# A change to a kernel

A Trainium2 kernel in Tile. Each change is traced through the code before it is run; then its result is given, and at the end why.

## The inputs

From the reference program:

~~~python
D_MODEL = 2048
BATCH = 1
SEQ = 512
DEPTH = 1
HEAD_DIM = 128
N_MIX_HEADS = D_MODEL // HEAD_DIM
A_HEADS = N_MIX_HEADS // 4
B_HEADS = (N_MIX_HEADS - A_HEADS) // 2
C_HEADS = N_MIX_HEADS - A_HEADS - B_HEADS
A_DK = HEAD_DIM
A_DV = HEAD_DIM
A_W = A_HEADS * A_DK
B_W = B_HEADS * HEAD_DIM
C_W = C_HEADS * HEAD_DIM
MIX_W = A_W + B_W + C_W
IN_SPLITS = [A_W, A_W, A_W, A_W, B_W, B_W, B_W, B_HEADS, C_W, C_W, C_W]
IN_COLS = sum(IN_SPLITS)
A_CHUNK = 64
B_Q_BLOCK = 128
C_BLOCK = 256
C_TOPK = 3
C_Q_BLOCK = 64
D_FF = 5632
CONV_W = 3
PLE_DIM = 256
EPS = 1e-6
TINY = 1e-30
NEG = -1e30
kernel_name = "hymba_style_hgrn2_fox_moba_hybrid"
_drawn_inputs = setup_inputs
def setup_inputs(seed: int = 0) -> dict:
    key = jax.random.key(seed)
    ks = jax.random.split(key, 21)
    f32 = jnp.float32
    def nrm(k, shape, scale):
        return jax.random.normal(k, shape, f32) * scale
    return {
        "x": nrm(ks[0], (BATCH, SEQ, D_MODEL), 1.0),
        "p": nrm(ks[1], (DEPTH, BATCH, SEQ, PLE_DIM), 1.0),
        "attn_norm": 1.0 + nrm(ks[2], (DEPTH, D_MODEL), 0.02),
        "w_in": nrm(ks[3], (DEPTH, D_MODEL, IN_COLS), D_MODEL ** -0.5),
        "fox_bf": nrm(ks[4], (DEPTH, B_HEADS), 0.1),
        "lb_logits": nrm(ks[5], (DEPTH, A_W), 0.1),
        "hgrn_onorm": 1.0 + nrm(ks[6], (DEPTH, A_DV), 0.02),
        "fox_qnorm": 1.0 + nrm(ks[7], (DEPTH, HEAD_DIM), 0.02),
        "fox_knorm": 1.0 + nrm(ks[8], (DEPTH, HEAD_DIM), 0.02),
        "moba_qnorm": 1.0 + nrm(ks[9], (DEPTH, HEAD_DIM), 0.02),
        "moba_knorm": 1.0 + nrm(ks[10], (DEPTH, HEAD_DIM), 0.02),
        "w_out": nrm(ks[11], (DEPTH, MIX_W, D_MODEL), MIX_W ** -0.5),
        "ffn_norm": 1.0 + nrm(ks[12], (DEPTH, D_MODEL), 0.02),
        "w_gate": nrm(ks[13], (DEPTH, D_MODEL, D_FF), D_MODEL ** -0.5),
        "w_up": nrm(ks[14], (DEPTH, D_MODEL, D_FF), D_MODEL ** -0.5),
        "conv_w": nrm(ks[15], (DEPTH, CONV_W, D_FF), CONV_W ** -0.5),
        "conv_b": nrm(ks[16], (DEPTH, D_FF), 0.01),
        "w_down": nrm(ks[17], (DEPTH, D_FF, D_MODEL), D_FF ** -0.5),
        "ple_norm": 1.0 + nrm(ks[18], (DEPTH, D_MODEL), 0.02),
        "w_ple_gate": nrm(ks[19], (DEPTH, D_MODEL, D_MODEL), D_MODEL ** -0.5),
        "w_ple_proj": nrm(ks[20], (DEPTH, PLE_DIM, D_MODEL), PLE_DIM ** -0.5),
    }
def setup_inputs(seed=0):
    import zlib
    import numpy as np
    out = dict(_drawn_inputs(seed))
    spreads = {}
    factors = {'attn_norm': 4.015,
     'fox_bf': 4.382,
     'hgrn_onorm': 8.0,
     'fox_qnorm': 8.0,
     'fox_knorm': 8.0,
     'moba_qnorm': 8.0,
     'moba_knorm': 8.0,
     'ffn_norm': 11.855,
     'conv_b': 32.2,
     'ple_norm': 200.0,
     'p': 8.0,
     'w_ple_gate': 8.0,
     'w_ple_proj': 8.0}
    for name, (base, spread) in spreads.items():
        noise = np.random.default_rng([zlib.crc32(name.encode()), seed]).standard_normal(out[name].shape)
        drawn = base * np.exp(spread * noise) if base else spread * noise
        out[name] = __import__('jax').numpy.asarray(drawn.astype(out[name].dtype))
    for name, factor in factors.items():
        out[name] = (out[name] * factor).astype(out[name].dtype)
    return out
~~~

## The kernel

This version passes the check below. Parts that the changes do not touch are left out, as marked.

~~~python
import math
from contextlib import ExitStack
import concourse.bass as bass
import concourse.tile as tile
from concourse import mybir
from concourse._compat import with_exitstack
from concourse.masks import make_identity
F32 = mybir.dt.float32
F32R = mybir.dt.float32r
I32 = mybir.dt.int32
AF = mybir.ActivationFunctionType
ALU = mybir.AluOpType
AX = mybir.AxisListType
P = 128
T = 512
NT = T // P
D = 2048
KT = D // P
NB = 512
A_H, B_H, C_H = 4, 6, 6
D_FF = 5632
NJ = D_FF // NB
PLE = 256
EPS = 1e-6
TINY = 1e-30
NEG = -1e30
QSCALE = 128 ** -0.5
AQ, AFC, AI, AG = 0, 512, 1024, 1536
BQ, BK, BV, BF_ = 2048, 2816, 3584, 4352
# ... lines 30 to 42 stand in the diff
    ctx: ExitStack,
    tc: tile.TileContext,
    x, p, attn_norm, w_in, fox_bf, lb_logits, hgrn_onorm, fox_qnorm, fox_knorm,
    moba_qnorm, moba_knorm, w_out, ffn_norm, w_gate, w_up, conv_w, conv_b, w_down,
    ple_norm, w_ple_gate, w_ple_proj, out,
):
    nc = tc.nc
    PE, ACT, DVE, POOL, SP = nc.tensor, nc.scalar, nc.vector, nc.gpsimd, nc.sync
    x, p, out = x[0], p[0, 0], out[0]
# ... lines 52 to 65 stand in the diff
        return f"{s}_{uid[0]}"
    def page(s="pg", dt=F32):
        return pages.tile([P, NB], dt, tag="pg", name=name(s))
    def small(s="sm"):
        return spool.tile([P, 16], F32, tag="sm", name=name(s))
    def const(shape, s, dt=F32):
        return cpool.tile(shape, dt, tag=s, name=s)
    def mbank():
        return mpsum.tile([P, NB], F32, tag="m", name=name("m"))
    ident = const([P, P], "ident")
    make_identity(nc, ident)
    ones = const([P, P], "ones")
    POOL.memset(ones, 1.0)
    neghalf = const([P, 16], "neghalf")
    POOL.memset(neghalf, -0.5)
    warm = const([P, 1], "warm")
    def rsqrt(y, a, n):
        t = small("nt")
        POOL.tensor_tensor(y[:, :n], a[:, :n], neghalf[:, :n], op=ALU.pow)
        POOL.tensor_tensor(t[:, :n], y[:, :n], y[:, :n], op=ALU.mult)
        POOL.tensor_tensor(t[:, :n], t[:, :n], a[:, :n], op=ALU.mult)
        POOL.tensor_scalar(t[:, :n], t[:, :n], -0.5, 1.5, op0=ALU.mult, op1=ALU.add)
        POOL.tensor_tensor(y[:, :n], y[:, :n], t[:, :n], op=ALU.mult)
    groups = []
    bg = []
    later = []
    def tick():
        for g in list(bg):
            try:
                next(g)
            except StopIteration:
                bg.remove(g)
    def after(gen):
        def g():
            yield
            yield from gen
        bg.append(g())
    def drain(*gens):
        for g in gens:
            while g in bg:
                try:
                    next(g)
# ... lines 108 to 197 stand in the diff
            tick()
    def rows_to_columns(parts, t):
        n = sum(r for _, r in parts)
        raw = page("rows")
        POOL.memset(raw[:, :P], 0.0)
        o = 0
        for ap, r in parts:
            SP.dma_start(raw[o : o + r, :P], ap)
            o += r
        for _ in range(10):
            yield
        ps = mbank()
        PE.transpose(ps[:, :P], raw[:, :P], ident)
        yield
        DVE.tensor_copy(t, ps[:, :n])
        yield
    def rows(ap, r):
        return ap.rearrange("o (r c) -> (o r) c", c=P) if r > 1 else ap
    xp = [[None] * 4 for _ in range(4)]
    xk = [None] * 4
    def load_xk(kt):
        xk[kt] = page("x").rearrange("p (t c) -> p t c", t=4)
        SP.dma_start(xk[kt], x[:, kt * P : kt * P + P].rearrange("(t p) c -> p t c", p=P))
    def load_x(c):
        for t in range(NT):
            xp[t][c] = page("x")
            SP.dma_start(xp[t][c], x[t * P : t * P + P, c * NB : c * NB + NB])
    g_attn = const([P, KT], "g_attn")
    gains = const([P, 41], "gains")
    def load_g_attn():
        load_xk(0)
        raw = page("ga")
# ... lines 230 to 232 left out
        ps = mbank()
# ... lines 234 to 247 left out
    g_ffn, g_ple, lbl = gains[:, 0:KT], gains[:, KT : 2 * KT], gains[:, 32:36]
    g_on, g_fq, g_fk, g_mq, g_mk = (gains[:, 36 + i : 37 + i] for i in range(5))
    state = {}
    class Act:
        def __init__(self, gain):
            self.gain = gain
            self.h, self.l = [None] * KT, [None] * KT
            self.ss = const([P, 4, 7], name("ss"))
            POOL.memset(self.ss, 0.0)
            self.rstd = const([P, 4], name("rstd"))
            self.rb = None
            self.done = 0
            self.stats = 0
        def get(self, kt):
            return self.h[kt], self.l[kt]
        def turn(self, kt, src):
            c, o = kt // 4, (kt % 4) * P
            ps = mbank()
            for t in range(NT):
                s = src[t][c][:, o : o + P] if c or src is not xp else xk[kt][:, t, :]
                PE.transpose(ps[:, t * P : t * P + P], s, ident)
            self.h[kt], self.l[kt] = page("ah", F32R), page("al", F32R)
            gk = self.gain[:, kt : kt + 1]
            ACT.activation(self.h[kt], ps, AF.Copy, scale=gk)
            DVE.scalar_tensor_tensor(
                self.l[kt], ps, gk, self.h[kt].bitcast(F32), op0=ALU.mult, op1=ALU.subtract
            )
            self.done += 1
        def stat(self, t, c, src):
            junk = page("junk")
            ACT.activation(junk, src[t][c], AF.Square, accum_out=self.ss[:, t, 3 + c : 4 + c])
        def finish(self):
            a = small("a")
            DVE.tensor_reduce(a[:, :4], self.ss, axis=AX.X, op=ALU.add)
            POOL.tensor_scalar(a[:, :4], a[:, :4], 1.0 / D, EPS, op0=ALU.mult, op1=ALU.add)
            rsqrt(self.rstd, a, 4)
            self.stats = 1
        def broadcast(self):
            dg = page("dg")
            for t in range(NT):
                DVE.tensor_scalar(dg[:, t * P : t * P + P], ident, self.rstd[:, t : t + 1], None, op0=ALU.mult)
            yield
            yield
# ... lines 291 to 297 stand in the diff
            for t in range(NT):
                self.stat(t, c, src)
                yield
        def turn_gen(self, src, c):
            yield
            for k in range(4):
                self.turn(4 * c + k, src)
                yield
        def finish_gen(self, rb):
            self.finish()
            yield
            if rb:
                yield from self.broadcast()
                yield
    aT, cT, eT = Act(g_attn), Act(g_ffn), Act(g_ple)
    def need_turned(act):
        def need(kts):
            while act.done <= kts[-1]:
                assert bg
                tick()
        return need
    lb, oml = const([P, A_H], "lb"), const([P, A_H], "oml")
    def lower_bounds():
# ... lines 321 to 323 left out
        DVE.tensor_tensor(e[:, :n], lbl, m[:, :n], op=ALU.subtract)
# ... lines 325 to 333 left out
    def level_masks():
        for h in (1, 2, 4, 8, 16, 32, 64):
            nb = 64 // h
# ... lines 337 to 347 left out
            key = len(lvl) % 2
            if key == 0:
                state["mi"] = pages.tile([P, NB], I32, tag="pg", name=name("mi"))
# ... lines 351 to 359 left out
        DVE.tensor_tensor(a_q[b], ps, aT.rb, op=ALU.mult)
# ... lines 361 to 363 left out
        DVE.tensor_tensor(z, ps, aT.rb, op=ALU.mult)
        ACT.activation(f, z, AF.Sigmoid)
        ACT.activation(k, z, AF.Sigmoid, scale=-1.0)
        DVE.tensor_scalar(f, f, oml[:, b : b + 1], lb[:, b : b + 1], op0=ALU.mult, op1=ALU.add)
        DVE.tensor_scalar(f, f, TINY, None, op0=ALU.max)
# ... lines 369 to 376 left out
    def hgrn(heads):
        for h in heads:
# ... lines 379 to 450 left out
            sq, st, rs = page("asq"), small("ast"), small("ars")
# ... lines 452 to 472 left out
    units = [
        dict(heads=[("C", 0), ("C", 1), ("B", 4), ("B", 5)]),
        dict(heads=[("B", 0), ("B", 1), ("B", 2), ("B", 3)]),
        dict(heads=[("C", 2), ("C", 3), ("C", 4), ("C", 5)]),
# ... lines 477 to 479 left out
        for kind, i in heads:
# ... lines 481 to 497 left out
        ACT.activation(a, a, AF.Exp, scale=-1.0)
        ACT.activation(a, a, AF.Ln, bias=1.0)
        DVE.tensor_scalar(m, z, 0.0, None, op0=ALU.min)
# ... lines 501 to 513 left out
        ps = mbank()
# ... lines 515 to 522 left out
        ps = mbank()
# ... lines 524 to 531 left out
        POOL.iota(di, pattern=[[1, NB]], base=-(NB - P), channel_multiplier=-1)
# ... lines 533 to 538 left out
    def evac_qk(u, key):
        def evac(b, ps):
            t = page("nat")
            ACT.copy(t, ps)
            u.setdefault(key, [None] * 4)[b] = t
            if b == 3:
                g = prep(u, key)
                u["prep" + key] = g
                bg.append(g)
        return evac
    def evac_v(u, lo, n, gates=False, last=True):
        def evac(b, ps):
            v = u.setdefault("v", [None] * 4)
            if v[b] is None:
                v[b] = (page("vh", F32R), page("vl", F32R))
            r = aT.rstd[:, b : b + 1]
            vh, vl = (t[:, lo : lo + n] for t in v[b])
            ACT.activation(vh, ps[:, :n], AF.Copy, scale=r)
            DVE.scalar_tensor_tensor(vl, ps[:, :n], r, vh.bitcast(F32), op0=ALU.mult, op1=ALU.subtract)
            if gates:
                DVE.scalar_tensor_tensor(
                    fox["z"][:, b, :], ps[:, n : n + B_H], aT.rstd[:, b : b + 1], fox["bf"],
                    op0=ALU.mult, op1=ALU.add,
                )
            if b == 3:
                if gates:
                    bg.append(fox_gates())
                if last:
                    u["vdone"] = True
        return evac
    def prep(u, key):
        nat = u[key]
        heads = u["heads"]
        st, c = small("qst"), small("qc")
# ... lines 573 to 579 left out
        rb = aT.rstd.unsqueeze(2).to_broadcast([P, 4, 4])
# ... lines 581 to 585 left out
        POOL.tensor_tensor(cv, cv, rb, op=ALU.mult)
# ... lines 587 to 596 left out
        for h in range(4):
# ... lines 598 to 602 left out
            kind = heads[h][0]
# ... lines 604 to 620 left out
    def attention(u):
        heads = u["heads"]
        tiles = [(h, i) for h in range(4) for i in range(NT)]
        S, Pt, Tp, pts, hv, pvs = {}, {}, {}, {}, {}, {}
        sums, parts = {}, {}
        def setup(h):
            kind, idx = heads[h]
# ... lines 628 to 637 left out
        def split(h):
            parts[h] = []
            for t in (u["qT"][h], u["kT"][h]):
                th, tl = page("th", F32R), page("tl", F32R)
                ACT.copy(th, t)
                DVE.tensor_tensor(tl, t, th.bitcast(F32), op=ALU.subtract)
                parts[h] += [th, tl]
        def gate(h):
            kind, idx = heads[h]
# ... lines 647 to 655 left out
        def bias(n):
            h, i = tiles[n]
            kind, idx = heads[h]
# ... lines 659 to 666 left out
            else:
                sl = 2.0 ** (-8.0 * (idx + 1) / C_H)
# ... lines 669 to 710 left out
        def turned(n):
# ... lines 712 to 715 left out
            src = Tp.pop(n)[:, : (i + 1) * P].rearrange("p (j t) -> p j t", t=P)
            ACT.copy(ph, src)
            DVE.tensor_tensor(pl, src, ph.bitcast(F32), op=ALU.subtract)
        def pv(h):
# ... lines 720 to 723 left out
            for j in range(NT):
                o = pvs[h][:, j * P :]
                vh, vl = (t[:, h * P : h * P + P] for t in u["v"][j])
# ... lines 727 to 729 left out
        def finish(h):
            kind, idx = heads[h]
            kt = (A_H if kind == "B" else A_H + B_H) + idx
# ... lines 733 to 743 left out
        for n in range(len(tiles) + 3):
# ... lines 745 to 760 left out
            if n < len(tiles):
# ... lines 762 to 764 left out
                if i == 3 and h < 3:
                    split(h + 1)
            if n >= 5 and (n - 5) % 4 == 0:
                yield from pv((n - 5) // 4)
            yield
    def split_mix(kts):
        for kt in kts:
            mixh[kt], mixl[kt] = page("mh", F32R), page("ml", F32R)
            ACT.copy(mixh[kt], mix[kt])
            DVE.tensor_tensor(mixl[kt], mix[kt], mixh[kt].bitcast(F32), op=ALU.subtract)
            mix[kt] = None
            yield
    hp = [[None] * 4 for _ in range(4)]
    def load_h(c):
        for t in range(NT):
            hp[t][c] = page("h")
            SP.dma_start(hp[t][c], x[t * P : t * P + P, c * NB : c * NB + NB])
            yield
    def evac_o1(c):
        def evac(b, ps):
            DVE.tensor_tensor(hp[b][c], ps, hp[b][c], op=ALU.add)
        return evac
    def evac_o2(c):
# ... lines 788 to 796 stand in the diff
            yield from act.finish_gen(rb)
    conv = {}
    gg = {}
    hid = {}
    def conv_constants():
        r = lambda ap: ap.rearrange("o (r c) -> (o r) c", c=P)
        n = D_FF // P
        conv["w01"], conv["w2b"] = const([P, 2 * n], "cw01"), const([P, 2 * n], "cw2b")
        yield from rows_to_columns([(r(conv_w[0][0:1]), n), (r(conv_w[0][1:2]), n)], conv["w01"])
        yield
        yield from rows_to_columns([(r(conv_w[0][2:3]), n), (r(conv_b), n)], conv["w2b"])
        yield
    def conv_col(k, ct):
        n = D_FF // P
# ... lines 811 to 855 stand in the diff
        pt = [page("p") for _ in range(2)]
        for t in range(NT):
            SP.dma_start(pt[t // 2][:, (t % 2) * PLE : (t % 2) * PLE + PLE], p[t * P : t * P + P, :])
        yield
        yield
        for k in range(2):
            ps = mbank()
            for t in range(NT):
                o = (t % 2) * PLE + k * P
                PE.transpose(ps[:, t * P : t * P + P], pt[t // 2][:, o : o + P], ident)
            ph[k], pl[k] = page("ph", F32R), page("pl", F32R)
# ... lines 867 to 877 stand in the diff
            m = NB // 2 if (b, c) == (3, 3) else NB
            for o in range(0, NB, m):
                s, sg = slice(o, o + m), page("sg")
                ACT.activation(sg[:, s], ps[:, s], AF.Sigmoid, scale=eT.rstd[:, b : b + 1])
                DVE.tensor_tensor(sg[:, s], sg[:, s], q[:, s], op=ALU.mult)
                DVE.tensor_tensor(sg[:, s], sg[:, s], hp[b][c][:, s], op=ALU.add)
                SP.dma_start(out[b * P : b * P + P, c * NB + o : c * NB + o + m], sg[:, s])
        return evac
    allk = list(range(KT))
    krow = lambda kt: kt * P
    need_a = need_turned(aT)
    def once(fn):
        done = []
        def need(kts):
            if not done:
                done.append(1)
                fn()
        return need
    first = [[0], [1], [2], [3], [4, 5], [6, 7], [8, 9, 10, 11], [12, 13, 14, 15]]
    groups.append(Group(2, w_in, krow, [(AI, NB)], aT.get, allk, evac_ai, need=need_a, kgs=first))
    groups.append(Group(1, w_in, krow, [(AQ, NB)], aT.get, allk, evac_aq))
    groups.append(Group(1, w_in, krow, [(AFC, NB)], aT.get, allk, evac_af))
    def evac_ag_last(b, ps):
        evac_ag(b, ps)
        if b == 3:
            state["ag"] = 1
    groups.append(Group(2, w_in, krow, [(AG, NB)], aT.get, allk, evac_ag_last))
    for n, u in enumerate(units):
        heads = u["heads"]
        need = None
        if n == 0:
            need = once(lambda: bg.extend([fox_constants(), moba_constants()]))
        if n == 2:
            vneed = once(lambda: (drain(*state["A"]), bg.append(split_mix([0, 1, 2, 3]))))
        groups.append(Group(2, w_in, krow, columns(heads, BQ, CQ), aT.get, allk, evac_qk(u, "q"), need=need))
        groups.append(Group(2, w_in, krow, columns(heads, BK, CK), aT.get, allk, evac_qk(u, "k")))
        if n == 0:
            groups.append(
                Group(2, w_in, krow, [(BV + 4 * P, 2 * P + B_H)], aT.get, allk, evac_v(u, 256, 256, True, False), kpg=8, kpc=4)
            )
            groups.append(Group(2, w_in, krow, [(CV, 2 * P)], aT.get, allk, evac_v(u, 0, 256), kpg=8, kpc=4))
        else:
            groups.append(
                Group(2, w_in, krow, columns(heads, BV, CV), aT.get, allk, evac_v(u, 0, NB), need=vneed if n == 2 else None)
            )
    units[1]["split"] = units[2]["split"] = True
    mk = lambda kt: (mixh[kt], mixl[kt])
    order1 = [0, 1, 2, 3, 8, 9, 10, 11, 4, 5, 6, 7]
    for c in range(4):
        def need(kts, c=c):
            if c == 0 and kts[0] == 0:
                drain(units[0]["attn"])
                bg.append(split_mix([8, 9, 10, 11]))
                bg.append(load_h(0))
            if c == 0 and kts[0] == 4:
                drain(units[1]["attn"])
            while c == 0 and mixh[kts[-1]] is None:
                tick()
            if c < 3 and kts[0] == 8:
# ... lines 937 to 967 stand in the diff
        load_xk(1)
        advance_dma(2)
        load_xk(2)
        advance_dma(3)
        load_xk(3)
        advance_split(1)
        aT.turn(0, xp)
        def stat_k(kt):
            sq = page("sq")
            ACT.activation(sq, xk[kt].rearrange("p t c -> p (t c)"), AF.Square)
            DVE.tensor_reduce(aT.ss[:, :, kt], sq.rearrange("p (t c) -> p t c", t=4), axis=AX.X, op=ALU.add)
        plan = {}
        def at(n, fn, *args):
            plan.setdefault(n, []).append((fn, args))
        for i in (1, 2, 3):
            at(4 * i - 3, aT.turn, i, xp)
            at(4 * i - 3, load_x, i)
        for i in range(4):
            at(12 + 2 * i, aT.turn, 4 + i, xp)
            at(13 + 2 * i, stat_k, i)
        for i in range(8):
            at(20 + i, aT.turn, 8 + i, xp)
        for i, n in enumerate((20, 21, 22, 23, 24, 24, 25, 25, 26, 26, 27, 27)):
            at(n, aT.stat, i % 4, 1 + i // 4, xp)
# ... lines 992 to 1005 left out
def kernel(**inputs):
# ... lines 1007 to 1013 left out
    for name in _INS:
        a = _np.ascontiguousarray(inputs[name])
        arrays[f"in_{name}_dram"] = a
        args.append(nc.dram_tensor(f"in_{name}_dram", a.shape, _mybir.dt.from_np(a.dtype), kind="ExternalInput").ap())
    for i, (shape, dtype) in enumerate(_OUTS):
        dt = _mybir.dt.from_np(_np.dtype(dtype))
        args.append(nc.dram_tensor(f"out_{i}_dram", shape, dt, kind="ExternalOutput").ap())
# ... lines 1021 to 1025 left out
~~~

## The check

Each version is built for the chip and then run in the instruction-level simulator with its race detector on. The run must end, and the outputs must be finite and agree with the reference within bounds. A version can fail by a data race, a semaphore race, a deadlock, NaN or inf, wrong values, a read of memory that it has not written, or a refusal by the build. The simulator fills memory that was never written with NaN and refuses most reads of bytes that still belong to an earlier tile. Tile gives a tile its slot at its first write; tiles of one tag take their slots in the order in which the code first writes them, while other ready work may be reordered; a deadlock over slots is found when the kernel is built.

## Change 1, to the kernel above

~~~diff
--- before.py
+++ after.py
@@ -30,13 +30,14 @@
 CQ, CK, CV = 4358, 5126, 5894
 CHUNK = 1056
 class Group:
-    def __init__(self, form, w, rows, cols, act, kts, evac, need=None, kpg=4, kpc=2, kgs=None):
+    def __init__(self, form, w, rows, cols, act, kts, evac, need=None, kpg=4, kpc=2, kgs=None, banks="gggg"):
         self.form, self.w, self.rows, self.cols, self.act = form, w, rows, cols, act
         self.n = sum(n for _, n in cols)
         self.evac = evac
         self.need = need
         self.kgs = kgs or [kts[i : i + kpg] for i in range(0, len(kts), kpg)]
         self.kpc = kpc
+        self.banks = banks
         self.ps = None
 @with_exitstack
 def hybrid_layer_kernel(
@@ -52,14 +53,21 @@
     w_in, w_out, w_gate, w_up = w_in[0], w_out[0], w_gate[0], w_up[0]
     w_down, w_ple_gate, w_ple_proj = w_down[0], w_ple_gate[0], w_ple_proj[0]
     wpool = ctx.enter_context(tc.tile_pool(name="wpool", bufs=4))
-    pages = ctx.enter_context(tc.tile_pool(name="pages", bufs=67))
+    pages = ctx.enter_context(tc.tile_pool(name="pages", bufs=69))
     cpool = ctx.enter_context(tc.tile_pool(name="cpool", bufs=1))
     spool = ctx.enter_context(tc.tile_pool(name="spool", bufs=40))
-    bpool = ctx.enter_context(tc.tile_pool(name="bpool", bufs=1))
     dpool = ctx.enter_context(tc.tile_pool(name="dpool", bufs=1, space=bass.MemoryType.DRAM))
     gpsum = ctx.enter_context(tc.tile_pool(name="gpsum", bufs=4, space=bass.MemoryType.PSUM))
     mpsum = ctx.enter_context(tc.tile_pool(name="mpsum", bufs=4, space=bass.MemoryType.PSUM))
+    bctx = ExitStack()
+    bpool = bctx.enter_context(tc.tile_pool(name="bpool", bufs=1))
     ctx.enter_context(tc.manual_schedule())
+    xp_ = {}
+    def open_xpool():
+        bctx.close()
+        xp_["p"] = ctx.enter_context(tc.tile_pool(name="xpool", bufs=2, reuse_waits="tile"))
+    def xtile(tag):
+        return xp_["p"].tile([P, 1024], F32, tag=tag, name=name(tag))
     uid = [0]
     def name(s):
         uid[0] += 1
@@ -108,90 +116,228 @@
                 except StopIteration:
                     bg.remove(g)
     chunks = []
-    wstate = {"dma": 0, "split": 0}
-    class Chunk:
-        pass
-    def chunk_dma(c):
-        g = c.g
-        c.raw = wpool.tile([P, CHUNK], F32, tag="raw", name=name("raw"), bufs=3)
-        v = c.raw[:, : c.nk * g.n].rearrange("p (k n) -> p k n", k=c.nk)
-        o = 0
-        r0 = g.rows(c.kts[0])
-        for c0, n in g.cols:
-            SP.dma_start(
-                v[:, :, o : o + n],
-                g.w[r0 : r0 + c.nk * P, c0 : c0 + n].rearrange("(k p) n -> p k n", p=P),
-            )
-            o += n
-    def chunk_split(c):
-        m = c.nk * c.g.n
+    wstate = {"dma": 0, "split": 0, "pre": 0, "raws": 0}
+    def raw_tile():
+        wstate["raws"] += 1
+        return wpool.tile([P, CHUNK], F32, tag="raw", name=name("raw"), bufs=3)
+    def split_into(c, src, m):
         c.h = wpool.tile([P, CHUNK], F32R, tag="wh", name=name("wh"), bufs=4)
         c.l = wpool.tile([P, CHUNK], F32R, tag="wl", name=name("wl"), bufs=4)
-        ACT.copy(c.h[:, :m], c.raw[:, :m])
-        DVE.tensor_tensor(c.l[:, :m], c.raw[:, :m], c.h[:, :m].bitcast(F32), op=ALU.subtract)
-        c.raw = None
-    def advance_dma(upto):
+        ACT.copy(c.h[:, :m], src)
+        DVE.tensor_tensor(c.l[:, :m], src, c.h[:, :m].bitcast(F32), op=ALU.subtract)
+    class Chunk:
+        raw_need = 1
+        look = 3
+        def __init__(self, g, kts):
+            self.g, self.kts, self.nk = g, kts, len(kts)
+        def dma(self):
+            g = self.g
+            self.raw = raw_tile()
+            v = self.raw[:, : self.nk * g.n].rearrange("p (k n) -> p k n", k=self.nk)
+            o = 0
+            r0 = g.rows(self.kts[0])
+            for c0, n in g.cols:
+                SP.dma_start(
+                    v[:, :, o : o + n],
+                    g.w[r0 : r0 + self.nk * P, c0 : c0 + n].rearrange("(k p) n -> p k n", p=P),
+                )
+                o += n
+        def pre(self):
+            pass
+        def split(self):
+            m = self.nk * self.g.n
+            split_into(self, self.raw[:, :m], m)
+            self.raw = None
+            wstate["raws"] -= 1
+    class Pair:
+        def __init__(self, w, ct, dst):
+            self.w, self.ct, self.dst = w, ct, dst
+        def block(self, t, r, c):
+            n0 = (self.ct + c) * P
+            v = self.w.rearrange("(m r p) n -> r p m n", r=2, p=P)[r]
+            SP.dma_start(t[:, :1024].rearrange("p (m n) -> p m n", m=8), v[:, :, n0 : n0 + P])
+    OPERAND = dict(P1="A11", P2="A12", P3="S4", P4="A22", P5="S1", P6="S2", P7="S3")
+    class Product:
+        look = 4
+        def __init__(self, pair, kind):
+            self.pair, self.kind = pair, kind
+            self.raw_need = 1 if kind in ("P1", "P5", "P2") else 0
+        def dma(self):
+            p_ = self.pair
+            if self.kind == "P1":
+                p_.b11 = raw_tile()
+                p_.block(p_.b11, 0, 0)
+            elif self.kind == "P5":
+                p_.b12 = raw_tile()
+                p_.block(p_.b12, 0, 1)
+            elif self.kind == "P6":
+                p_.b22 = xtile("b22")
+                p_.block(p_.b22, 1, 1)
+            elif self.kind == "P2":
+                p_.b21 = raw_tile()
+                p_.block(p_.b21, 1, 0)
+        def pre(self):
+            p_, n = self.pair, 1024
+            if self.kind == "P5":
+                p_.t1 = xtile("T")
+                DVE.tensor_tensor(p_.t1, p_.b12[:, :n], p_.b11[:, :n], op=ALU.subtract)
+                wstate["raws"] -= 1
+            elif self.kind == "P6":
+                p_.t2 = xtile("T")
+                DVE.tensor_tensor(p_.t2, p_.b22, p_.t1, op=ALU.subtract)
+            elif self.kind == "P7":
+                p_.t3 = xtile("T")
+                DVE.tensor_tensor(p_.t3, p_.b22, p_.b12[:, :n], op=ALU.subtract)
+                wstate["raws"] -= 1
+            elif self.kind == "P4":
+                DVE.tensor_tensor(p_.t2, p_.b21[:, :n], p_.t2, op=ALU.subtract)
+                wstate["raws"] -= 1
+        def split(self):
+            p_ = self.pair
+            src = dict(
+                P1=lambda: p_.b11, P2=lambda: p_.b21, P3=lambda: p_.b22, P4=lambda: p_.t2, P5=lambda: p_.t1,
+                P6=lambda: p_.t2, P7=lambda: p_.t3,
+            )[self.kind]()
+            split_into(self, src[:, :1024], 1024)
+    def advance_dma(upto, must=False):
         while wstate["dma"] < min(upto, len(chunks)):
-            chunk_dma(chunks[wstate["dma"]])
+            c = chunks[wstate["dma"]]
+            if wstate["raws"] + c.raw_need > 3:
+                assert not must
+                return
+            c.dma()
             wstate["dma"] += 1
     def advance_split(upto):
         while wstate["split"] < min(upto, len(chunks)):
-            advance_dma(wstate["split"] + 1)
-            chunk_split(chunks[wstate["split"]])
+            n = wstate["split"]
+            advance_dma(n + 1, True)
+            ahead = n + 2 if n + 1 < len(chunks) and isinstance(chunks[n + 1], Product) else n + 1
+            advance_dma(ahead, True)
+            while wstate["pre"] < min(ahead, len(chunks)):
+                chunks[wstate["pre"]].pre()
+                wstate["pre"] += 1
+            chunks[n].split()
             wstate["split"] += 1
-            advance_dma(wstate["split"] + 3)
+            advance_dma(n + 1 + chunks[n].look)
+    def run_group(g, i, kts, cs, nxt):
+        last = i == len(g.kgs) - 1
+        if g.need:
+            g.need(kts)
+        advance_split(cs[-1].i + 1)
+        nb = len(g.banks)
+        if i == 0:
+            g.ps = [None] * nb
+        for b in range(nb):
+            if b < len(nxt):
+                advance_split(nxt[b].i + 1)
+            if i == 0:
+                g.ps[b] = gpsum.tile([P, NB], F32, tag="g", name=name("g")) if g.banks[b] == "g" else mbank()
+            ps = g.ps[b]
+            n = min(g.n, NB)
+            cc, t = b // 4, b % 4
+            for c in cs:
+                vh = c.h[:, : c.nk * g.n].rearrange("p (k n) -> p k n", k=c.nk)
+                vl = c.l[:, : c.nk * g.n].rearrange("p (k n) -> p k n", k=c.nk)
+                for k, kt in enumerate(c.kts):
+                    ah, al = g.act(kt)
+                    st = i == 0 and kt == kts[0]
+                    sp = last and kt == kts[-1]
+                    if g.form == 1:
+                        wh, wl = vh[:, k, b * P : b * P + P], vl[:, k, b * P : b * P + P]
+                        PE.matmul(ps, wh, ah, start=st, stop=False)
+                        PE.matmul(ps, wh, al, start=False, stop=False)
+                        PE.matmul(ps, wl, ah, start=False, stop=sp)
+                    else:
+                        o = ps[:, :n]
+                        th, tl = ah[:, t * P : t * P + P], al[:, t * P : t * P + P]
+                        ch, cl = vh[:, k, cc * NB : cc * NB + n], vl[:, k, cc * NB : cc * NB + n]
+                        PE.matmul(o, th, ch, start=st, stop=False)
+                        PE.matmul(o, th, cl, start=False, stop=False)
+                        PE.matmul(o, tl, ch, start=False, stop=sp)
+            while later:
+                later.pop(0)()
+            if last:
+                later.append(lambda g=g, b=b, ps=ps: g.evac(b, ps))
+            tick()
+        if last:
+            g.ps = None
+    def run_product(c):
+        p_, kind = c.pair, c.kind
+        if c.need:
+            c.need()
+        advance_split(c.i + 3)
+        m = T // 2
+        if kind == "P1":
+            p_.x = gpsum.tile([P, NB], F32, tag="g", name=name("x"))
+        elif kind == "P2":
+            p_.y = mbank()
+        elif kind == "P5":
+            p_.z = mbank()
+        ps = dict(P1="x", P6="x", P7="x", P4="x", P2="y", P5="z", P3="z")[kind]
+        ps = getattr(p_, ps)[:, :m]
+        st, sp = kind in ("P1", "P2", "P5"), kind in ("P1", "P6", "P7", "P4", "P2", "P5", "P3")
+        vh = c.h[:, :1024].rearrange("p (k n) -> p k n", k=8)
+        vl = c.l[:, :1024].rearrange("p (k n) -> p k n", k=8)
+        for k in range(8):
+            ah, al = sop[OPERAND[kind], k]
+            PE.matmul(ps, vh[:, k, :], ah, start=st and k == 0, stop=False)
+            PE.matmul(ps, vh[:, k, :], al, start=False, stop=False)
+            PE.matmul(ps, vl[:, k, :], ah, start=False, stop=sp and k == 7)
+            if k == 3:
+                tick()
+        while later:
+            later.pop(0)()
+        later.append(lambda: evac_product(p_, kind))
+        tick()
+    def evac_product(p_, kind):
+        m = T // 2
+        x = p_.x[:, :m]
+        if kind == "P1":
+            p_.s = [page("ps") for _ in range(2)]
+            p_.u = [page("pu") for _ in range(2)]
+            p_.s1, p_.s2, p_.s3 = p_.s[0][:, :m], p_.s[0][:, m:], p_.s[1][:, :m]
+            ACT.copy(p_.s1, x)
+        elif kind == "P6":
+            ACT.copy(p_.s2, x)
+        elif kind == "P2":
+            DVE.tensor_tensor(p_.u[0][:, :m], p_.y[:, :m], p_.s1, op=ALU.add)
+        elif kind == "P7":
+            ACT.copy(p_.s3, x)
+            DVE.tensor_tensor(p_.u[1][:, m:], p_.z[:, :m], p_.s3, op=ALU.add)
+        elif kind == "P4":
+            ACT.copy(p_.u[0][:, m:], x)
+        elif kind == "P3":
+            DVE.tensor_tensor(p_.u[1][:, :m], p_.z[:, :m], p_.s2, op=ALU.add)
+            bg.append(store_pair(p_))
+    def store_pair(p_):
+        for c in range(2):
+            yield
+            yield
+            SP.dma_start(p_.dst(p_.ct + c), p_.u[c])
+    sop = {}
     def run_groups(on_start=None):
         flat = []
         for g in groups:
+            if isinstance(g, Product):
+                g.i = len(chunks)
+                chunks.append(g)
+                flat.append((g, 0, None, [g]))
+                continue
             for i, kts in enumerate(g.kgs):
                 cs = []
                 for a in range(0, len(kts), g.kpc):
-                    c = Chunk()
-                    c.g, c.kts, c.nk = g, kts[a : a + g.kpc], len(kts[a : a + g.kpc])
+                    c = Chunk(g, kts[a : a + g.kpc])
                     c.i = len(chunks)
                     chunks.append(c)
                     cs.append(c)
                 flat.append((g, i, kts, cs))
         on_start()
         for n, (g, i, kts, cs) in enumerate(flat):
-            last = i == len(g.kgs) - 1
-            if g.need:
-                g.need(kts)
-            advance_split(cs[-1].i + 1)
             nxt = flat[n + 1][3] if n + 1 < len(flat) else []
-            if i == 0:
-                g.ps = [None] * 4
-            for b in range(4):
-                if b < len(nxt):
-                    advance_split(nxt[b].i + 1)
-                if i == 0:
-                    g.ps[b] = gpsum.tile([P, NB], F32, tag="g", name=name("g"))
-                ps = g.ps[b]
-                for c in cs:
-                    vh = c.h[:, : c.nk * g.n].rearrange("p (k n) -> p k n", k=c.nk)
-                    vl = c.l[:, : c.nk * g.n].rearrange("p (k n) -> p k n", k=c.nk)
-                    for k, kt in enumerate(c.kts):
-                        ah, al = g.act(kt)
-                        st = i == 0 and kt == kts[0]
-                        sp = last and kt == kts[-1]
-                        if g.form == 1:
-                            wh, wl = vh[:, k, b * P : b * P + P], vl[:, k, b * P : b * P + P]
-                            PE.matmul(ps, wh, ah, start=st, stop=False)
-                            PE.matmul(ps, wh, al, start=False, stop=False)
-                            PE.matmul(ps, wl, ah, start=False, stop=sp)
-                        else:
-                            o = ps[:, : g.n]
-                            th, tl = ah[:, b * P : b * P + P], al[:, b * P : b * P + P]
-                            PE.matmul(o, th, vh[:, k, :], start=st, stop=False)
-                            PE.matmul(o, th, vl[:, k, :], start=False, stop=False)
-                            PE.matmul(o, tl, vh[:, k, :], start=False, stop=sp)
-                while later:
-                    later.pop(0)()
-                if last:
-                    later.append(lambda g=g, b=b, ps=ps: g.evac(b, ps))
-                tick()
-            if last:
-                g.ps = None
+            if isinstance(g, Product):
+                run_product(g)
+            else:
+                run_group(g, i, kts, cs, nxt)
         while later:
             later.pop(0)()
         while bg:
@@ -291,7 +437,7 @@
             ps = mbank()
             for t in range(NT):
                 PE.matmul(ps[:, t * P : t * P + P], ones, dg[:, t * P : t * P + P], start=True, stop=True)
-            self.rb = page("rb")
+            self.rb = page("rb") if self is aT else const([P, NB], "rb")
             yield
             DVE.tensor_copy(self.rb, ps)
         def stat_gen(self, src, c):
@@ -788,9 +934,68 @@
         def evac(b, ps):
             DVE.tensor_tensor(hp[b][c], ps, hp[b][c], op=ALU.add)
             if b == 3:
-                bg.append(cT.turn_gen(hp, c))
-                bg.append(stats_then(cT, c, True))
+                bg.append(operands(c))
         return evac
+    hd = {}
+    def operands(c):
+        yield
+        m = T // 2
+        at = [xtile("T").rearrange("p (i t) -> p i t", i=2) for _ in range(2)]
+        for k in range(4):
+            kt = 4 * c + k
+            ps = mbank()
+            for t in range(NT):
+                PE.transpose(ps[:, t * P : t * P + P], hp[t][c][:, k * P : k * P + P], ident)
+            ACT.activation(at[k % 2][:, k // 2, :], ps, AF.Copy, scale=g_ffn[:, kt : kt + 1])
+            yield
+        a11, a21 = at[0][:, :, :m], at[0][:, :, m:]
+        a12, a22 = at[1][:, :, :m], at[1][:, :, m:]
+        def temp(a, b, op):
+            t = page("st").rearrange("p (i t) -> p i t", i=2)
+            DVE.tensor_tensor(t, a, b, op=op)
+            return t
+        def high(key, src):
+            h = page("sh", F32R).rearrange("p (i t) -> p i t", i=2)
+            ACT.copy(h, src)
+            return key, src, h
+        def low(key, src, h):
+            l = page("sl", F32R).rearrange("p (i t) -> p i t", i=2)
+            DVE.tensor_tensor(l, src, h.bitcast(F32), op=ALU.subtract)
+            for i in range(2):
+                sop[key, 2 * c + i] = h[:, i, :], l[:, i, :]
+        p1 = high("A11", a11)
+        s1 = temp(a21, a22, ALU.add)
+        p5 = high("S1", s1)
+        low(*p1)
+        s2 = temp(s1, a11, ALU.subtract)
+        yield
+        p6 = high("S2", s2)
+        low(*p5)
+        p2 = high("A12", a12)
+        low(*p6)
+        yield
+        s3 = temp(a11, a21, ALU.subtract)
+        p7 = high("S3", s3)
+        low(*p2)
+        p4 = high("A22", a22)
+        low(*p7)
+        yield
+        s4 = temp(a12, s2, ALU.subtract)
+        p3 = high("S4", s4)
+        low(*p4)
+        low(*p3)
+        state["operands"] = c
+        yield
+        for t in range(NT):
+            cT.stat(t, c, hp)
+            hd[t, c] = dpool.tile([P, NB], F32, tag=name("hd"), name=name("hd"))
+            SP.dma_start(hd[t, c], hp[t][c])
+            yield
+        if c == 3:
+            yield from cT.finish_gen(True)
+    def need_operands():
+        while state.get("operands") != 3:
+            tick()
     def stats_then(act, c, rb):
         yield from act.stat_gen(hp, c)
         if c == 3:
@@ -811,45 +1016,96 @@
         if k < 2:
             return conv["w01"][:, k * n + ct : k * n + ct + 1]
         return conv["w2b"][:, (k - 2) * n + ct : (k - 2) * n + ct + 1]
-    def evac_gate(j):
+    gd, ud = {}, {}
+    def pair_dst(d):
+        def dst(ct):
+            d[ct] = dpool.tile([P, T], F32, tag=name("gu"), name=name("gu"))
+            return d[ct]
+        return dst
+    NC = D_FF // P
+    cur = {"kt": -1}
+    gp = {}
+    def gated_load():
+        for kt in range(NC):
+            while kt > cur["post"] + 2 or kt not in gd or kt not in ud:
+                yield
+            g, u = page("g"), page("u")
+            SP.dma_start(g, gd[kt])
+            SP.dma_start(u, ud[kt])
+            gp[kt] = g, u
+            yield
+    def gated(kt):
+        g, u = gp.pop(kt)
+        z = page("z")
+        DVE.tensor_tensor(z, g, cT.rb, op=ALU.mult)
+        ACT.activation(g, z, AF.Identity, scale=conv_col(2, kt), bias=conv_col(3, kt))
+        yield
+        DVE.scalar_tensor_tensor(
+            g[:, 1:], z[:, : T - 1], conv_col(1, kt), g[:, 1:], op0=ALU.mult, op1=ALU.add
+        )
+        DVE.scalar_tensor_tensor(
+            g[:, 2:], z[:, : T - 2], conv_col(0, kt), g[:, 2:], op0=ALU.mult, op1=ALU.add
+        )
+        ACT.activation(g, g, AF.Gelu_apprx_tanh)
+        yield
+        DVE.tensor_tensor(u, g, u, op=ALU.mult)
+        hid_raw[kt] = u
+        yield from hid_split(kt)
+    hid_raw = {}
+    def hid_split(kt):
+        u = hid_raw[kt]
+        hh, hl = page("hh", F32R), page("hl", F32R)
+        ACT.copy(hh, u)
+        yield
+        DVE.tensor_tensor(hl, u, hh.bitcast(F32), op=ALU.subtract)
+        hid[kt] = hh, hl
+        yield
+    def gated_all():
+        for kt in range(NC):
+            while kt > cur["kt"] + 4 or kt not in gp:
+                yield
+            cur["post"] = kt
+            bg.append(gated(kt))
+            yield
+            yield
+            yield
+    def split_all():
+        for kt in range(NC):
+            while kt > cur["kt"] + 4:
+                yield
+            bg.append(hid_split(kt))
+            yield
+            yield
+            yield
+    def load_h2(cs):
+        for c in cs:
+            for t in range(NT):
+                hp[t][c] = page("h")
+                SP.dma_start(hp[t][c], hd[t, c])
+                yield
+    def need_hidden(kts):
+        while kts[-1] not in hid:
+            assert bg
+            tick()
+        cur["kt"] = kts[-1]
+    def evac_down(cs):
         def evac(b, ps):
-            ct = 4 * j + b
-            z, y = page("z"), page("y")
-            DVE.tensor_tensor(z, ps, cT.rb, op=ALU.mult)
-            ACT.activation(y, z, AF.Identity, scale=conv_col(2, ct), bias=conv_col(3, ct))
-            gg[j, b] = y
-            def rest():
-                DVE.scalar_tensor_tensor(
-                    y[:, 1:], z[:, : T - 1], conv_col(1, ct), y[:, 1:], op0=ALU.mult, op1=ALU.add
-                )
-                DVE.scalar_tensor_tensor(
-                    y[:, 2:], z[:, : T - 2], conv_col(0, ct), y[:, 2:], op0=ALU.mult, op1=ALU.add
-                )
+            c, t = cs[b // 4], b % 4
+            DVE.scalar_tensor_tensor(
+                hp[t][c], ps, cT.rstd[:, t : t + 1], hp[t][c], op0=ALU.mult, op1=ALU.add
+            )
+            if t == 3:
+                bg.append(stats_then(eT, c, False))
+                turns.append(c)
+                if c == 2:
+                    bg.append(turn_all())
+        return evac
+    turns = []
+    def turn_all():
+        for c in range(4):
+            while c not in turns:
                 yield
-                ACT.activation(y, y, AF.Gelu_apprx_tanh)
-                POOL.tensor_tensor(y, y, cT.rb, op=ALU.mult)
-                yield
-            after(rest())
-        return evac
-    def evac_up(j):
-        def evac(b, ps):
-            y = gg.pop((j, b))
-            DVE.tensor_tensor(y, ps, y, op=ALU.mult)
-            hh, hl = page("hh", F32R), page("hl", F32R)
-            ACT.copy(hh, y)
-            hid[4 * j + b] = (hh, hl)
-            def rest():
-                DVE.tensor_tensor(hl, y, hh.bitcast(F32), op=ALU.subtract)
-                yield
-            after(rest())
-        return evac
-    def evac_down(j, c):
-        def evac(b, ps):
-            DVE.tensor_tensor(hp[b][c], ps, hp[b][c], op=ALU.add)
-            if b == 3 and j == NJ - 1:
-                bg.append(eT.turn_gen(hp, c))
-                bg.append(stats_then(eT, c, False))
-        return evac
+            yield from eT.turn_gen(hp, c)
     ph, pl = [None] * 2, [None] * 2
     pp = {}
     def load_p():
@@ -867,11 +1123,27 @@
             ACT.copy(ph[k], ps)
             DVE.tensor_tensor(pl[k], ps, ph[k].bitcast(F32), op=ALU.subtract)
             yield
+    ppd = {}
     def evac_pp(c):
         def evac(b, ps):
+            if b % 2 == 0:
+                pp["t"] = xtile("b22")
+                ACT.copy(pp["t"][:, :NB], ps)
+            else:
+                t = pp["t"]
+                DVE.tensor_copy(t[:, NB:], ps)
+                ppd[c, b // 2] = dpool.tile([P, 2 * NB], F32, tag=name("ppd"), name=name("ppd"))
+                d = ppd[c, b // 2]
+                def store():
+                    yield
+                    SP.dma_start(d, t)
+                after(store())
+        return evac
+    def load_pp(c):
+        for b in range(NT):
             pp[b, c] = page("pp")
-            ACT.copy(pp[b, c], ps)
-        return evac
+            SP.dma_start(pp[b, c], ppd[c, b // 2][:, (b % 2) * NB : (b % 2) * NB + NB])
+            yield
     def evac_ple(c):
         def evac(b, ps):
             q = pp.pop((b, c))
@@ -937,31 +1209,56 @@
                 bg.append(load_h(c + 1))
         groups.append(Group(2, w_out, krow, [(c * NB, NB)], mk, order1, evac_o1(c), need=need))
     for c in range(4):
-        need = once(lambda: (drain(units[2]["attn"]), bg.append(conv_constants()))) if c == 0 else None
+        need = None
+        if c == 0:
+            need = once(lambda: (drain(units[2]["attn"]), open_xpool(), bg.append(conv_constants())))
+        elif c == 2:
+            need = once(lambda: bg.append(load_p()))
         groups.append(Group(2, w_out, krow, [(c * NB, NB)], mk, [12, 13, 14, 15], evac_o2(c), need=need))
-    def ffn1(j, w, evac):
-        groups.append(
-            Group(1, w, krow, [(j * NB, NB)], cT.get, allk, evac(j), need=need_turned(cT) if j == 0 else None)
-        )
-    def ffn2(j):
-        rows_ = lambda kt: kt * P
-        for c in range(4):
-            groups.append(
-                Group(2, w_down, rows_, [(c * NB, NB)], hid.__getitem__, [4 * j + k for k in range(4)], evac_down(j, c))
-            )
-    ffn1(0, w_gate, evac_gate)
-    ffn1(0, w_up, evac_up)
-    for j in range(1, NJ):
-        ffn1(j, w_gate, evac_gate)
-        ffn2(j - 1)
-        if j == NJ - 1:
-            groups[-1].need = once(lambda: bg.append(load_p()))
-        ffn1(j, w_up, evac_up)
     for c in range(4):
         groups.append(Group(2, w_ple_proj, krow, [(c * NB, NB)], lambda kt: (ph[kt], pl[kt]), [0, 1], evac_pp(c)))
-    ffn2(NJ - 1)
+    pairs = []
+    for q in range(NC // 2):
+        pairs.append(Pair(w_gate, 2 * q, pair_dst(gd)))
+        pairs.append(Pair(w_up, 2 * q, pair_dst(ud)))
+    order = [(0, "P1")]
+    for r in range(len(pairs)):
+        order += [(r, "P5"), (r, "P6"), (r, "P2"), (r, "P7"), (r + 1, "P1"), (r, "P4"), (r, "P3")]
+    for r, kind in order:
+        if r < len(pairs):
+            c = Product(pairs[r], kind)
+            c.need = None
+            groups.append(c)
+            if (r, kind) == (0, "P1"):
+                c.need = need_operands
+            if (r, kind) == (len(pairs) - 1, "P6"):
+                def begin_down():
+                    cur["post"] = -1
+                    bg.extend([gated_load(), gated_all()])
+                c.need = begin_down
+    for cs in ((0, 1), (2, 3)):
+        def need(kts, cs=cs):
+            if kts[0] == 0:
+                cur["kt"] = -1
+                if cs[0]:
+                    hid.clear()
+                    bg.append(split_all())
+            if kts[0] == NC - 6:
+                bg.append(load_h2(cs))
+            if cs[0] and kts[0] == NC - 2:
+                bg.append(load_pp(0))
+            need_hidden(kts)
+        groups.append(
+            Group(2, w_down, krow, [(cs[0] * NB, 2 * NB)], hid.__getitem__, list(range(NC)), evac_down(cs),
+                  need=need, kpg=2, kpc=1, banks="mmmmgggg")
+        )
+    need_e = need_turned(eT)
     for c in range(4):
-        groups.append(Group(2, w_ple_gate, krow, [(c * NB, NB)], eT.get, allk, evac_ple(c), need=need_turned(eT)))
+        def need(kts, c=c):
+            if c < 3 and kts[0] == 8:
+                bg.append(load_pp(c + 1))
+            need_e(kts)
+        groups.append(Group(2, w_ple_gate, krow, [(c * NB, NB)], eT.get, allk, evac_ple(c), need=need))
     def start():
         load_g_attn()
         advance_dma(1)
~~~

### Trace

1. The hunks in order.
- `Group` gains `banks`.
- Pages grow from 67 to 69. `bpool` is moved last and closed by `open_xpool`, and `xpool` (`bufs=2`, tags `T` and `b22`, [128,1024] F32) opens after it.
- `Chunk`, `Pair`, `Product`, the `raws` counter, `pre`, `run_group` and `run_product` replace the weight path.
- `rb` of `cT` becomes a const.
- `evac_o2` now appends `operands(c)`. This writes `T` tiles, pages, `sop`, and `hd` in DRAM.
- Gate and up become seven-product pairs stored in DRAM. `gated` and `hid_split` rebuild the hidden activations.
- `evac_down` works over eight banks.
- `pp` goes through DRAM.
- The group order changes.

2. Is the seven-product algebra right? With A as the activations and B as the weights, `t1`=B12-B11, `t2`=B22-t1 and `t3`=B22-B12. Then `p_.t2` becomes B21-t2, the negative of the usual T4. Bank x accumulates P1, P6, P7 and P4, so x ends as P1+P6+P7+A22(B21-t2)=C21, copied to `u[0][:, m:]`. `u[0][:, :m]` is P2+P1=C11. `u[1][:, m:]` is P5+s3=C22. `u[1][:, :m]` is P5+P3+s2=C12. All four are right.

3. Do the k blocks match? `"(m r p) n -> r p m n"` gives kt=2m+r. `at[k % 2][:, k // 2, :]` with key `2 * c + i` gives m=2c+k//2 and r=k%2. For c=3, k=3: kt=15, m=7, r=1. They agree.

4. Are partial sums in x read before the next product adds? P1's evac is popped after the next product's matmuls and before P6's. P6's is popped after P2 and before P7. Except in the last pair, P7's is popped after (r+1,P1), which writes another x, and before P4. P5 in z is read in the P7 evac, before P3. `st and k == 0` is set only for P1, P2 and P5. The later products start without clearing, and the Trainium skill's PSUM page says such matmuls add where the bit is set and that a synchronised mid-group read is allowed. Each x, y and z is its own bank tile, so no other start clears its bits.

5. Do the `raw` slots fit three?
- In the first pair `pre(P5)` lowers `raws` before `split(P1)` reads b11, but the next `advance_dma` follows that split, so the tile's last read is already written in the code.
- Steady state: b11,b12 (2); b21 (3); after `pre(P5)`, b12 and b21 (2); b11' (3); `pre(P7)` leaves 2; b12' (3); `pre(P4)` leaves 2.
- The `must` assertion holds on this path.

6. Is `T` within two slots in the product loop? t1 is written in `pre(P5)`. t2 is written in `pre(P6)`, which runs just before `split(P5)`. t3 comes at n=P2, after t1's last read. t1' comes at n=P3, after t2's read in `split(P4)` and t3's in `split(P7)`. At most two are live.

7. Is `T` within two slots in `operands`? Each call takes two: `at = [xtile("T")... for _ in range(2)]`. The producing groups have kts `[12, 13, 14, 15]` with kpg=4, so one pass and four `tick()` calls each. Evac b=3 of group c is popped in b=0 of the next group, then `bg.append(operands(c))` and a tick follow. By hand:
- c=1 b=0: op0 first yield.
- c=1 b=1: op0 k=0 writes T#1.
- c=1 b=2: op0 k=1 writes T#2.
- c=1 b=3: op0 k=2.
- c=2 b=0: op0 k=3; op1 is appended and takes its first yield.
- c=2 b=1: op0 does `p1`, `s1`, `p5`, `low(*p1)`, `s2`; then op1 k=0 makes the first write of T#3.
- c=2 b=2: op0 does `p6 = high("S2", s2)`, `low(*p5)`, `p2` from a12, `low(*p6)`; op1 k=1 writes T#4.
- c=2 b=3: op0 does `s3 = temp(a11, a21, ...)`, the last read of T#1, and reads a22.
- c=3 b=0: op0 reads a12 and a22, the last reads of T#2.

8. Does anything hold op1 back? `need` for c=1 and c=3 is None, and for c=2 it only appends `load_p()`. `state["operands"]` is read only by `need_operands`, before the first product. `tick` advances every generator in the list. No printed line serialises them, so T#3 is first written while T#1 and T#2 are both still to be read.

9. Does that merely stall, or close a cycle? T#3's first write is `ACT.activation(at[k % 2][:, k // 2, :], ps, ...)` on ACT. It needs T#1 or T#2 released. T#1's last reader is the DVE `s3`, behind `low(*p6)` on DVE. `low(*p6)` needs the ACT copy of S2, which the code writes after the T#3 activation. ScalarE and VectorE queues are strict FIFO per the Trainium skill's PSUM page. T#2's release needs ACT copies of a12 and a22, also behind that activation. With the order kept as written, the cycle is ACT(T#3) → DVE(s3) → DVE(low p6) → ACT(copy S2) → ACT(T#3). The kernel enters `tc.manual_schedule()`, whose name and the careful tick placement point to written order. If ready work could overtake the activation before queueing, the copies would go first and the cycle would open. That is the main uncertainty.

10. Is `load_p` finished before the `pp` groups? It starts at c=2 b=0, and its k=1 part runs on its fourth tick at c=2 b=3. `ph` and `pl` are set in time.

11. Do the eight-bank down groups starve `mbank`? The m banks b=0..3 of the second group are evacuated before `turn_all` makes its first transpose, since it is appended in the evac of c=2, t=3. The last pair's z is released after b=0, leaving room for m1 to m3.

12. Does closing `bpool` drop live data? The close follows `drain(units[2]["attn"])`. The lines that allocate in `bpool` are left out, as are some const sizes, so neither that nor the space total can be settled.

13. Weighing: algebra, raw slots and down banks hold. The `T` tag demands a third slot at c=2 b=1 on every run, and in written order its release sits behind its own write. This is met before any product runs, and the build would find it. The forecast is a deadlock over the `T` slots, with scheduler reordering as the one way out.

Verdict before the run: it deadlocks (chance of passing: 35 in 100).

### Result

The version deadlocked.

~~~text
DeadlockException: Deadlock detected!
Tile T_1261_7142 (needed by I-7149, InstActivation from kernel.py::949) is waiting for a slot of tag 'T' of pool 'xpool' (bufs=2); all of that tag's slots are held by T_1238_7032, T_1239_7033.
Tile raw_1286_7233 (needed by I-7234, InstDMACopy from kernel.py::140) is waiting for a slot of tag 'raw' of pool 'wpool' (bufs=3); all of that tag's slots are held by raw_1236_7016, raw_1247_7084, raw_1254_7116.
Tile m_1280_7214 (needed by I-7215, InstMatmult from kernel.py::1121) is waiting for a slot of tag 'm' of pool 'mpsum' (bufs=4); all of that tag's slots are held by m_1263_7144, m_1265_7164, m_1270_7174, m_1273_7183.
If the tiles on a line above must be live at the same time, raise bufs= for their tag or give some of them another tag.
  line 1318, in kernel: with _tile.TileContext(nc) as tc:
~~~

## Why change 1 failed

Another version passed the same check. Against the failing version (the hunks that bear on the fault; 3 others are left out):

~~~diff
--- before.py
+++ after.py
@@ -934,11 +934,29 @@
         def evac(b, ps):
             DVE.tensor_tensor(hp[b][c], ps, hp[b][c], op=ALU.add)
             if b == 3:
-                bg.append(operands(c))
+                state["h"] = c
+                if c == 0:
+                    bg.append(operands_all())
+                bg.append(stats_store(c))
         return evac
+    def operands_all():
+        for c in range(4):
+            while state["h"] < c:
+                yield
+            yield from operands(c)
+    def stats_store(c):
+        for t in range(NT):
+            cT.stat(t, c, hp)
+            yield
+        while state.get("operands", -1) < c:
+            yield
+        for t in range(NT):
+            hd[t, c] = dpool.tile([P, NB], F32, tag=name("hd"), name=name("hd"))
+            SP.dma_start(hd[t, c], hp[t][c])
+        if c == 3:
+            yield from cT.finish_gen(True)
     hd = {}
     def operands(c):
-        yield
         m = T // 2
         at = [xtile("T").rearrange("p (i t) -> p i t", i=2) for _ in range(2)]
         for k in range(4):
@@ -947,7 +965,8 @@
             for t in range(NT):
                 PE.transpose(ps[:, t * P : t * P + P], hp[t][c][:, k * P : k * P + P], ident)
             ACT.activation(at[k % 2][:, k // 2, :], ps, AF.Copy, scale=g_ffn[:, kt : kt + 1])
-            yield
+            if k % 2:
+                yield
         a11, a21 = at[0][:, :, :m], at[0][:, :, m:]
         a12, a22 = at[1][:, :, :m], at[1][:, :, m:]
         def temp(a, b, op):
@@ -968,7 +987,6 @@
         p5 = high("S1", s1)
         low(*p1)
         s2 = temp(s1, a11, ALU.subtract)
-        yield
         p6 = high("S2", s2)
         low(*p5)
         p2 = high("A12", a12)
@@ -979,20 +997,12 @@
         low(*p2)
         p4 = high("A22", a22)
         low(*p7)
-        yield
         s4 = temp(a12, s2, ALU.subtract)
         p3 = high("S4", s4)
         low(*p4)
         low(*p3)
         state["operands"] = c
         yield
-        for t in range(NT):
-            cT.stat(t, c, hp)
-            hd[t, c] = dpool.tile([P, NB], F32, tag=name("hd"), name=name("hd"))
-            SP.dma_start(hd[t, c], hp[t][c])
-            yield
-        if c == 3:
-            yield from cT.finish_gen(True)
     def need_operands():
         while state.get("operands") != 3:
             tick()
~~~

`xpool` has `bufs=2`, and each `operands(c)` takes two `T` tiles. `evac_o2` starts one generator per column block, and `tick()` advances all of them. In the third group's b=1 tick, block 0 has filled T_1238 and T_1239 and issued its work up to `s2`. Block 1 then issues its k=0 transposes and `ACT.activation(at[k % 2]...)`, the first write of T_1261. It is the I-7149 of the message: line 949 is this activation, and its bank m_1263_7144 and four transposes directly precede it.

T_1238 is free only after `s3 = temp(a11, a21, ...)`, and T_1239 only after `s4` and `low(*p4)`. These lines are written later. `s3` sits on DVE behind `low(*p6)`, which needs ACT's `high("S2", s2)` copy, and that copy is behind the waiting activation on ACT. The cycle closes. The raw and m waits in the message are likely consequences.

The deciding rule comes from the task's slot rule and the message: a slot is taken at first write, in written order; the cycle closes because under `tc.manual_schedule()` ACT and DVE keep the order written too. The repair's `operands_all` runs `yield from operands(c)` one block at a time, so all reads of a pair are written before the next first write. That cures this overlap. Dropping yields shortens each block's hold on its pair, and moving `stat` and the `hd` stores, which read no `T` tile, to `stats_store` lets the next block start sooner.

On a chip. The build stops while the instructions are being ordered, so no program exists and nothing reaches a chip.

The trace in hindsight. Steps 7 to 9 decided it: two tiles per call, overlapping generators, and the third tile's first write written ahead of `s3` and `s4`. The numbers recount: T_1238 and T_1239 are the held pair, and T_1261 is block 1's first tile, met at c=2 b=1. The result settles the doubt left in step 9, whether ready work could overtake the activation: it did not open the cycle. Step 12 rested on left-out lines for `bpool` and the space total. The failing build stopped at ordering, so its products and down groups were not run. Steps 2 to 6, 10 and 11 stay unconfirmed for that version. The trace named no second fault.

To carry over. When generators that each hold all slots of a tag are started once per block and advanced together, compare ticks per block with ticks between starts, and check that the last reads of the old tiles are written before the first write of the new ones.
